# A change to a kernel

A Trainium2 kernel in raw Bass. Each change is traced through the code before it is run; then its result is given, and at the end why.

## The inputs

From the reference program:

~~~python
D_MODEL = 1024
BATCH = 1
SEQ = 1024
DEPTH = 1
CHUNK = 64
Q_BLOCK = 128
SGU_CHUNK = 128
HEAD_DIM = 64
D_ATTN = D_MODEL // 2
N_ATTN_HEADS = D_ATTN // HEAD_DIM
D_SGU = D_MODEL // 2
SGU_GROUP_DIM = 64
N_SGU_GROUPS = D_SGU // SGU_GROUP_DIM
D_MIX = D_ATTN + D_SGU
D_IN = 3 * D_ATTN + N_ATTN_HEADS + 2 * D_SGU
D_FF = -(-8 * D_MODEL // (3 * 256)) * 256
EPS = 1e-6
D_MIX_2 = D_MODEL
SC_WIDTH = D_MIX_2 // 4
SC_GROUPS = 4
SC_KERNEL = 3
GDN_WIDTH = D_MIX_2 // 2
GDN_HEADS = 4
GDN_HEAD_DIM = GDN_WIDTH // GDN_HEADS
GDN_CONV = 4
GDN_CHUNK = 64
SB_WIDTH = D_MIX_2 - SC_WIDTH - GDN_WIDTH
SB_HEADS = 4
SB_HEAD_DIM = SB_WIDTH // SB_HEADS
SB_BLOCK = 128
D_FF_2 = 256 * ((8 * D_MODEL // 3 + 255) // 256)
FFN_CONV = 3
NORM_EPS = 1e-6
SPLIT_SIZES = (SC_WIDTH, SC_WIDTH, SC_WIDTH,
               GDN_WIDTH, GDN_WIDTH, GDN_WIDTH, GDN_WIDTH, GDN_HEADS, GDN_HEADS,
               SB_WIDTH, SB_WIDTH, SB_WIDTH)
_drawn_inputs = setup_inputs
def setup_inputs(seed=0):
    out = dict(first_inputs(seed))
    for name, value in second_inputs(seed + 1).items():
        if name != "x":
            out[name + "_2"] = value
    return out
def setup_inputs(seed=0):
    import zlib
    import numpy as np
    out = dict(_drawn_inputs(seed))
    spreads = {}
    factors = {'sgu_ln_g': 3.972,
     'sgu_ln_b': 8.0,
     'w_gdn_norm_2': 8.0,
     'w_norm_ffn_2': 4.312,
     'w_norm_final_2': 2.784}
    for name, (base, spread) in spreads.items():
        noise = np.random.default_rng([zlib.crc32(name.encode()), seed]).standard_normal(out[name].shape)
        drawn = base * np.exp(spread * noise) if base else spread * noise
        out[name] = __import__('jax').numpy.asarray(drawn.astype(out[name].dtype))
    for name, factor in factors.items():
        out[name] = (out[name] * factor).astype(out[name].dtype)
    return out
~~~

## The kernel

This version passes the check below. Parts that the changes do not touch are left out, as marked.

~~~python
from contextlib import ExitStack
import concourse.bass as bass
from concourse import mybir
ALU = mybir.AluOpType
ACT = mybir.ActivationFunctionType
AX = mybir.AxisListType.X
F32 = mybir.dt.float32
F32R = mybir.dt.float32r
BF16 = mybir.dt.bfloat16
P = 128
S = 1024
D = 1024
NT = S // P
KD = D // P
HALF = 512
# ... lines 16 to 20 left out
RING = 4
FF = 2816
FI = FF // 256
# ... lines 24 to 29 left out
def setup(nc, ctx, a):
    m = Machine()
    m.nc, m.ctx, m.a = nc, ctx, a
    m.at = lambda name, shape, off, dt=F32: nc.alloc_sbuf_tensor_at(name, shape, dt, offset=BASE + int(off * KB))
# ... lines 34 to 38 left out
    m.w_raw = m.at("w_raw", [P, RING, HALF], 96)
    m.w_hi = m.at("w_hi", [P, RING, HALF], 104, F32R)
    m.w_lo = m.at("w_lo", [P, RING, HALF], 112, F32R)
# ... lines 42 to 44 left out
    m.zero = m.at("zero", [P, 1], 206)
    m.eps = m.at("eps", [P, 1], 206.0625)
    m.loaded = [ctx.enter_context(nc.semaphore(f"slice_loaded{u}")) for u in range(RING)]
    m.hi_done = ctx.enter_context(nc.semaphore("slice_hi_done"))
    m.split = ctx.enter_context(nc.semaphore("slice_split"))
    m.used = ctx.enter_context(nc.semaphore("slice_used"))
    m.slices = 0
    m.sem = lambda name: ctx.enter_context(nc.semaphore(name))
# ... lines 53 to 68 left out
def load_first(m, sp, base, source):
    for u in range(RING):
        if base:
            sp.wait_ge(m.split, base + u + 1 - RING)
        dst, src = source(u)
        sp.dma_start(dst, src).then_inc(m.loaded[u], 16)
def split_slices(m, pool, base, count, start=0):
    r0 = base // RING
    with pool.Fori(start // RING, count // RING) as j:
        for u in range(RING):
            split_slice(m, pool, base + RING * j + u, r0 + j, u, False)
def split_slice(m, pool, n, r, u, fresh):
    zeros = m.zero[:, 0:1].to_broadcast([P, HALF])
    if not fresh:
        pool.wait_ge(m.used, n + 1 - RING)
    pool.wait_ge(m.loaded[u], 16 * r + 16)
    pool.tensor_tensor(m.w_hi[:, u, :], m.w_raw[:, u, :], zeros, ALU.add).then_inc(m.hi_done, 1)
    pool.wait_ge(m.hi_done, n + 1)
    pool.tensor_tensor(m.w_lo[:, u, :], m.w_raw[:, u, :], m.w_hi[:, u, :].bitcast(F32),
                       ALU.subtract).then_inc(m.split, 1)
# ... lines 89 to 100 left out
    sem = m.dve_step if name == "dve" else m.act_step
# ... lines 102 to 111 left out
def chunk_products(m, pe, base, chunk, token_major, wait_bank=None):
# ... lines 113 to 138 left out
def first_stage(m, x_sb, zu, zv, v, q, k_, sp_f, csum, sums_dram, w_sT):
# ... lines 140 to 155 left out
    sq_d, rdone, scl = (m.sem(n) for n in ("x_square_dve", "x_rstd_done", "x_scaled_done"))
    turned, t_hi, t_lo = m.sem("x_turned"), m.sem("x_hi"), m.sem("x_lo")
    evac, f_split, f_done, f_evac = m.sem("p1_evac"), m.sem("f_split"), m.sem("f_done"), m.sem("f_evac")
    summed, sums_out = m.sem("gates_summed"), m.sem("gate_sums_out")
# ... lines 160 to 168 left out
    with nc.Block() as block:
        @block.sync
        def _(sp):
# ... lines 172 to 202 left out
        def _(pool):
# ... lines 204 to 216 left out
            zeros = m.zero[:, 0:1].to_broadcast([P, HALF])
# ... lines 218 to 229 left out
        def _(pe):
            def turn(h, k):
                n = 8 * h + k
                pe.wait_ge(scl, 4 * (h + 1))
                if n >= 4:
                    pe.wait_ge(t_lo, n - 3)
                for j in range(4):
                    mm = pe.transpose(m.psum[4 + n % 4][:, j * P:(j + 1) * P], scaled[:, 4 * h + j, k * P:(k + 1) * P], m.ident[:, :])
                mm.then_inc(turned, 1)
# ... lines 239 to 246 left out
            for h in range(2):
                for k in range(KD):
                    if h == 0 and k < 4:
                        turn(0, 4 + k)
                    hi, lo = slice_of(k)
# ... lines 252 to 291 left out
        def _(act):
# ... lines 293 to 357 left out
        def _(dve):
# ... lines 359 to 426 left out
def mix1_stage(m, zu, zv, v, q, k_, sums_dram, w_sT, w_out):
    lead, base = Machine(), m.slices
# ... lines 429 to 480 left out
    def tensor(pe):
# ... lines 482 to 499 left out
        def turn(u, a):
            hp, i = units[u]
            pe.wait_ge(expd, 2 * u + a + 1)
            for g in range(1 + i // 4):
                n = at_group[(u, a, g)]
                if n >= 2:
                    if groups[n - 2][2] == 0:
                        pe.wait_ge(pta, copied(n - 2, "act"))
                    else:
                        pe.wait_ge(ptd, copied(n - 2, "dve"))
                else:
                    pe.wait_ge(sgu_out, 8)
                for j in range(4 * g, min(i + 1, 4 * g + 4)):
                    mm = pe.transpose(m.psum[4 + n % 2][:, (j % 4) * P:(j % 4 + 1) * P],
                                      sc[:, u % 3, a, j * P:(j + 1) * P], m.ident[:, :])
                mm.then_inc(turned, 1)
        def values(hh):
            hp, high = hh // 2, 1 - hh % 2
            u = 4 * hh + 3
            last = at_group[(u, 1, units[u][1] // 4)]
# ... lines 520 to 592 left out
    def vector(dve):
# ... lines 594 to 599 left out
        def score(u):
# ... lines 601 to 603 left out
            if u >= 3:
                last = at_group[(u - 3, 1, units[u - 3][1] // 4)]
# ... lines 606 to 671 left out
    def scalar(act):
# ... lines 673 to 678 left out
        def copies(u, a):
# ... lines 680 to 686 left out
            act.activation(pt[high][a][:, 0:w, (i % 4) * P:(i % 4 + 1) * P],
                           m.psum[4 + n % 2][:, 0:w * P].rearrange("p (j n) -> p j n", n=P),
                           ACT.Copy).then_inc(pta, 1)
        def spread(hh):
# ... lines 691 to 693 left out
            act.activation(rb[:, :], m.psum[7][:, :], ACT.Copy).then_inc(rows_in, 1)
# ... lines 695 to 768 left out
    lead.ready, lead.sums, lead.roots, lead.r_done, lead.hi, lead.lo, lead.scales = ready, sums, roots, r_done, early_hi, early_lo, ra
# ... lines 770 to 774 left out
        self.sem, self.base = sem, 0
def ge(eng, count, n):
    eng.wait_ge(count.sem, count.base + n)
# ... lines 778 to 781 left out
          "acc_in", "acc_added", "tile_done", "in_gain", "final_scaled", "final_stored", "next_hi", "next_lo")
QUADS = 2 * FI
ORDER = (4, 2, 3, 5, 7, 6, 1)
STEPS = [(0, 4), (0, 2), (1, 4), (1, 2), (0, 3), (0, 5), (0, 7), (0, 6), (0, 1), (1, 5), (1, 3), (1, 7), (1, 6), (1, 1)] + \
    [(q, x) for q in range(2, QUADS) for x in ORDER]
AT = {qx: g for g, qx in enumerate(STEPS)}
UP = len(STEPS)
# ... lines 789 to 791 left out
HID_AT = {5: 0, 2: 1, 6: 2, 7: 3, 1: 4, 3: 5, 4: 6}
# ... lines 793 to 795 left out
           1: ((0, 0, ALU.add), (1, 1, ALU.add)), 4: ((1, 0, ALU.add),), 2: ((1, 0, ALU.add),),
           7: ((0, 0, ALU.add),), 6: ((1, 1, ALU.subtract),)}
# ... lines 798 to 806 stand in the diff
    for e in range(UP):
        place.append(RING_UP[e % 6])
        before.append(e - 6 if e >= 6 else None)
        last[place[e]] = e
    low = [RING_UP[(UP + j) % 6] for j in range(6)]
    for j in range(2 * len(UNITS)):
        at = (low[:4] + list(RING_X) + low[4:])[j % 14] if j < 28 else (low[:4] + low[4:] + list(RING_DOWN))[(j - 28) % 12]
# ... lines 814 to 816 left out
        last[at] = UP + j // 2
    return place, before
SLOT, USED_BEFORE = ring_table()
def mlp_counts(m):
    m.mlp = {n: Count(m.sem(n)) for n in COUNTS}
    m.mlp_raw = [Count(m.sem(f"raw_in{p}")) for p in range(LOADS)]
def mlp_stage(m, tag, w_out, lead, load_x, gcol, w_up, w_down, x_sb, conv, gain, store, next_gcol=None, nxt=None):
    nc = m.nc
    base, c0 = m.slices, m.chunks
# ... lines 826 to 829 left out
    PAD = 2
    T = (slice(0, HALF), slice(HALF, S))
    (evac, in_x, in_x2, filled, sq, logd, rdone, scl, turned, x_f, x_hi, x_lo, x_lop, x_dif, x_out,
     summed, whi, wlo, lod, wused, copied, cop, tap, mid, acted, sig, hid, hsd, hid_out,
     in_acc, dn_ev, tdone, in_g, final, stored, t_hi, t_lo) = (m.mlp[n] for n in COUNTS)
    raw_in = m.mlp_raw
    big_hi, big_lo = m.at("big_hi" + tag, [P, 12, HALF], 0, F32R), m.at("big_lo" + tag, [P, 12, HALF], 152, F32R)
    scaled = m.at("scaled" + tag, [P, 4, D], 184)
# ... lines 838 to 844 stand in the diff
    b22 = m.at("b22" + tag, [P, KQ, HALF], 112)
    d6_hi, d6_lo = m.at("d6_hi" + tag, [P, KQ, HALF], 160, F32R), m.at("d6_lo" + tag, [P, KQ, HALF], 168, F32R)
    d6 = m.at("d6" + tag, [P, KQ, HALF], 168)
# ... lines 848 to 854 stand in the diff
    nxt_hi, nxt_lo = m.at("end_hi" + tag, [P, 4, HALF], 168, F32R), m.at("end_lo" + tag, [P, 4, HALF], 176, F32R)
    ss, rs = m.at("mlp_ss" + tag, [P, 3, NT], 200.5), m.at("mlp_rstd" + tag, [P, 3, NT], 200.625)
    x_mid = nc.dram_tensor("x_mid" + tag, [S, D], F32, kind="Internal").ap()
    hid_dram = nc.dram_tensor("hidden_between" + tag, [FI, 7, P, HALF], F32, kind="Internal").ap()
    up_v = w_up.rearrange("(s k p) n -> k p s n", s=2, p=P)
    L = QUADS - 1
# ... lines 861 to 877 left out
    def operand(e):
        if e < UP:
            return STEPS[e][1], 0, W_OP[STEPS[e][1]]
        gi, x, p = UNITS[(e - UP) // 2]
        return (x, 1, (0,)) if (e - UP) % 2 == 0 else (x, 2, D_OP[x])
    sum_number, n = {}, 0
# ... lines 884 to 890 left out
    def pool_lows(u):
        return UP + sum(not both_low(p) for _, _, p in UNITS[:u + 1])
    def dve_lows(u):
        return u + 1 + sum(both_low(p) for _, _, p in UNITS[:u + 1])
    def lows_done(eng, u):
# ... lines 896 to 901 stand in the diff
    def four(ap):
        return ap.rearrange("p (k n) -> p k n", k=KQ)
# ... lines 904 to 913 stand in the diff
        ge(eng, raw_in[q % 2], 64 * (q // 2 + 1))
    def unit_in(eng, u):
        i = u % LOADS
        before = sum(16 * (1 + len(D_OP[UNITS[v][1]][:2])) for v in range(i, u + 1, LOADS))
        ge(eng, raw_in[i], (64 * FI if i < 2 else 0) + before)
# ... lines 919 to 927 left out
    for g_, (q, x) in enumerate(STEPS):
# ... lines 929 to 949 left out
    N = len(UNITS)
    E = UP + end_of(5)
    TAIL = N - BY_TILE
    ADDED = added(6, 3)
# ... lines 954 to 970 left out
    with nc.Block() as block:
        @block.sync
        def _(sp):
            if lead is not None:
                lead.sync(sp)
            for n in range(4 if lead is None else 8, 16):
                u, (k, c) = n % RING, (n // 2, n % 2) if lead is None else (n % 4, n // 4 % 2)
                sp.wait_ge(m.split, base + n + 1 - RING)
                sp.dma_start(m.w_raw[:, u, :], w_out[k * P:(k + 1) * P, c * HALF:(c + 1) * HALF]).then_inc(m.loaded[u], 16)
            def load_up(q, k):
                col = (q % 2) * FF + (q // 2) * 256
                sp.dma_start(w_raw[q % 2][:, k, :, :], up_v[k][:, :, col:col + 256]).then_inc(raw_in[q % 2].sem, 16)
            def store_whole(p):
                ge(sp, hid, 2 * p + 2)
                sp.dma_start(hid_dram[p, HID_AT[3]], mix[:, 2, T[0]]).then_inc(hid_out.sem, 16)
                sp.dma_start(hid_dram[p, HID_AT[4]], mix[:, 3, T[1]]).then_inc(hid_out.sem, 16)
            def store_sums(p):
                ge(sp, hsd, 3 * p + 3)
                sp.dma_start(hid_dram[p, 0:4].rearrange("x p n -> p x n"), hsum[:, :, :]).then_inc(hid_out.sem, 16)
                sp.dma_start(hid_dram[p, HID_AT[1]], hsum1[:, :]).then_inc(hid_out.sem, 16)
            for k in range(KQ):
                sp.wait_ge(m.split, base + 12 + k + 1)
                load_up(0, k)
            sp.wait_ge(m.used, base + 8)
            for k in range(KQ):
                load_up(1, k)
            for q in range(2, QUADS):
# ... lines 998 to 1005 left out
                if q >= 5 and q % 2 and conv:
                    store_sums((q - 5) // 2)
            def load_unit(u):
                gi, x, p = UNITS[u]
                i = u % LOADS
                if u == 0:
# ... lines 1012 to 1047 stand in the diff
            if nxt is None:
                for t in range(NT):
                    put(t)
                ge(sp, stored, 16 * NT)
# ... lines 1052 to 1059 stand in the diff
                nxt.load_small(sp)
                nxt.sync(sp)
        @block.gpsimd
        def _(pool):
            zeros = m.zero[:, 0:1].to_broadcast([P, HALF])
            if lead is not None:
                lead.gpsimd(pool)
            for n in range(4 if lead is None else 8, 16):
                u, r = n % RING, base // RING + n // RING
                hi, lo = place(n)
                pool.wait_ge(m.loaded[u], 16 * r + 16)
                pool.tensor_tensor(hi, m.w_raw[:, u, :], zeros, ALU.add).then_inc(m.hi_done, 1)
                pool.wait_ge(m.hi_done, base + n + 1)
                pool.tensor_tensor(lo, m.w_raw[:, u, :], hi.bitcast(F32), ALU.subtract).then_inc(m.split, 1)
# ... lines 1074 to 1091 left out
            for e in range(9, UP):
                low(e)
# ... lines 1094 to 1101 stand in the diff
        @block.tensor
        def _(pe):
            def turn_half(h, i):
                n, k = 8 * h + i, turn_order(h, i)
                ge(pe, scl, 4 * (h + 1))
# ... lines 1107 to 1117 left out
            for part, c, kk in [(0, c, k) for k in range(KD) for c in range(2)] if lead is None else \
                    [(part, c, kk) for part in range(2) for c in range(2) for kk in range(KP)]:
                n, k = number(part, c, kk), feature(part, kk)
                hi, lo = place(n)
                pe.wait_ge(m.split, base + n + 1)
# ... lines 1123 to 1136 left out
            for c in range(2):
                for part in range(parts):
                    for t in range(4, NT):
                        tok = slice(t * P, (t + 1) * P)
                        ge(pe, evac, 8 * parts if n < 4 else 8 * parts + n - 3)
                        for kk in range(KP):
                            k = feature(part, kk)
                            hi, lo = place(number(part, c, kk))
# ... lines 1145 to 1147 left out
                            if kk % 4 == 3:
                                mm.then_inc(m.used, 1)
# ... lines 1150 to 1179 left out
            def product(e, between=None):
# ... lines 1181 to 1184 left out
                for k in range(KQ):
                    hi, lo = x_op(x, k)
# ... lines 1187 to 1195 left out
                mm.then_inc(wused.sem, 1)
# ... lines 1197 to 1204 left out
            def tile_product(u, t, first_, last_):
                gi, x, p = UNITS[u]
# ... lines 1207 to 1212 left out
                if t == 3:
                    mm.then_inc(wused.sem, 1)
# ... lines 1215 to 1235 left out
            for u in range(TAIL):
                gi, x, p = UNITS[u]
# ... lines 1238 to 1260 left out
            if nxt is not None:
                nxt.tensor(pe, turn_next, t_lo.sem, dn_ev.sem)
# ... lines 1263 to 1276 left out
        def _(act):
# ... lines 1278 to 1283 left out
            def high(e):
# ... lines 1285 to 1287 left out
                elif e < UP:
                    act.wait_ge(m.used, base + (8 if e < 2 or (e < 4) == (lead is not None) and e < 5 else 16))
# ... lines 1290 to 1299 left out
                act.activation(shaped(ring_hi[SLOT[e]][:, :], e), source(e), ACT.Copy).then_inc(whi.sem, 1)
            def corner(q, i, j):
                return raw[:, 2 * (q % 2) + i, PAD + j * HALF:PAD + (j + 1) * HALF]
            def copy_corner(e):
# ... lines 1304 to 1313 left out
                act.activation(corner(q, i, j), m.psum[banks(q)[x]][:, :], ACT.Copy).then_inc(copied.sem, 1)
# ... lines 1315 to 1343 left out
            def head_square(t):
# ... lines 1345 to 1350 left out
                act.dma_start(x_mid[t * P:(t + 1) * P, :], x_sb[:, t, :]).then_inc(x_out.sem, 16)
            def high_x(dst, src):
                act.activation(dst, src, ACT.Copy).then_inc(x_hi.sem, 1)
# ... lines 1354 to 1399 left out
            def first_square(t):
                ge(act, dn_ev, added(5 if t < 4 else 6, t % 4))
                square_rstd(act, 1, t, acc[t // 4][:, t % 4, :], spare[t // 4][:, t % 4, :])
# ... lines 1403 to 1410 left out
            for g_ in range(5, UP + N):
# ... lines 1412 to 1426 left out
                if 0 <= u < N:
                    high(UP + 2 * u)
                    high(UP + 2 * u + 1)
                if g_ == UP + 14:
                    act.preload_act_table_set(LN_EXP)
# ... lines 1432 to 1437 stand in the diff
            if nxt is None:
                for t in range(4, NT):
                    first_square(t)
            else:
# ... lines 1442 to 1455 stand in the diff
        @block.vector
        def _(dve):
# ... lines 1458 to 1467 left out
            def scale_tile(h, j):
# ... lines 1469 to 1472 left out
                dve.tensor_scalar(scaled[:, j, :], x_sb[:, t, :], rs[:, 0, t:t + 1], None, ALU.mult).then_inc(scl.sem, 1)
            def first_half(j):
                ge(dve, x_f, 2 * j + 2)
                dve.tensor_tensor(xt_lo_f[:, KQ + j, T[0]], xf[:, KQ + j, :], xf[:, j, :], ALU.subtract).then_inc(x_dif.sem, 1)
# ... lines 1477 to 1482 left out
            def sum_of(e):
# ... lines 1484 to 1486 left out
                if n >= 3:
# ... lines 1488 to 1490 left out
                    else:
                        lows_done(dve, (before - UP) // 2)
# ... lines 1493 to 1502 stand in the diff
            ge(dve, in_x, 64)
# ... lines 1504 to 1520 left out
            g_ = 0
            for c in range(2):
                for part in range(parts):
                    for t in range(4, NT):
                        dve.wait_ge(m.used, base + (g_ + 1) * (2 // parts))
# ... lines 1526 to 1589 left out
            def taps(q, n):
                r, h = PIECES[n]
                i, c, first = q // 2, 2 * (q % 2) + r, PAD + h * HALF
# ... lines 1593 to 1613 left out
            def sum_hidden(p, n):
# ... lines 1615 to 1620 left out
                elif n == 1:
                    dve.tensor_tensor(hsum[:, 2:4, :], mix[:, 2:4, T[0]], mix[:, 2:4, T[1]], ALU.subtract).then_inc(hsd.sem, 1)
                else:
                    dve.tensor_tensor(hsum1[:, :], mix[:, 2, T[0]], mix[:, 3, T[1]], ALU.add).then_inc(hsd.sem, 1)
# ... lines 1625 to 1629 left out
            def add_tile(gi, t):
                x = DOWN[gi]
                if t < 3:
# ... lines 1633 to 1640 stand in the diff
                        ge(dve, dn_ev, added(gi - 1, 3))
                    dve.tensor_tensor(to, to, m.psum[4 * (1 - gi % 2) + t][:, :], op).then_inc(dn_ev.sem, 1)
            def normed(t):
                ge(dve, rdone, rank[1, t])
                x = acc[t // 4][:, t % 4, :]
                dve.scalar_tensor_tensor(x, x, rs[:, 1, t:t + 1], g[:, :], ALU.mult, ALU.mult).then_inc(final.sem, 1)
            def rescale(t):
                ge(dve, rdone, rank[2, t])
                ge(dve, final, t + 1)
                dve.tensor_scalar(spare[t // 4][:, t % 4, :], acc[t // 4][:, t % 4, :], rs[:, 2, t:t + 1], None,
                                  ALU.mult).then_inc(scl.sem, 1)
            def low_next(n):
                h, k = n // KD, n % KD
                ge(dve, t_hi, n + 1)
                dve.scalar_tensor_tensor(m.xt_lo[:, k, T[h]], m.psum[n % 4][:, :], m.cols[:, next_gcol + k:next_gcol + k + 1],
                                         m.xt_hi[:, k, T[h]].bitcast(F32), ALU.mult, ALU.subtract).then_inc(t_lo.sem, 1)
            add_corner(1)
            add_corner(3)
            for g_ in range(5, UP + N):
# ... lines 1660 to 1680 left out
                if q % 2 and q >= 0 and d == ((6 if q < L else 3) if conv else 2):
                    times(q, 0)
                if conv and q % 2 == 0 and q >= 2 and 4 <= d < 7:
                    sum_hidden(q // 2 - 1, d - 4)
                if conv and q == L and 4 <= d < 7:
# ... lines 1686 to 1692 stand in the diff
                        else:
                            add_tile(gi, 2 * (u - end_of(gi) - 1))
                            add_tile(gi, 2 * (u - end_of(gi) - 1) + 1)
                if g_ in (E + 3, E + 4):
                    if g_ == E + 3:
# ... lines 1698 to 1700 left out
            if nxt is None:
                for t in range(4):
                    add_tile(6, t)
                    normed(4 + t)
            else:
                for t in range(4):
                    rescale(t)
                add_tile(6, 0)
# ... lines 1709 to 1721 stand in the diff
                rescale(7)
                for k in range(4, 2 * KD):
                    low_next(k)
                nxt.vector(dve)
    m.slices += 16
    if nxt is not None:
        m.slices += nxt.slices
        m.chunks += nxt.chunks
    for name, n in (("proj_evac", 16 * parts), ("proj_x", 64), ("proj_x2", 64), ("proj_filled", 8 * parts),
                    ("mlp_square", counts["square"]), ("mlp_log", counts["square"]), ("mlp_rstd_done", counts["square"]),
                    ("mlp_scaled", 16), ("mlp_turned", 32), ("x_read", 12), ("x_high", 28), ("x_low", 17), ("x_low_pool", 12),
# ... lines 1733 to 1739 stand in the diff
        raw_in[i].base += (64 * FI if i < 2 else 0) + sum(16 * (1 + len(D_OP[UNITS[u][1]][:2])) for u in range(i, N, LOADS))
HG = 4
MASKS = 23
def proj2_stage(m, sc, qkv, gz, sqk, sv, gates):
    a, nxt = m.a, Machine()
# ... lines 1745 to 1747 left out
    conv = m.at("conv", [P, 2, S], 184)
# ... lines 1749 to 1758 left out
    NC = len(pieces)
# ... lines 1760 to 1762 left out
    def place(c, n):
# ... lines 1764 to 1766 left out
        if c < 5 and i < 18:
            return qkv[:, i - 6, :]
# ... lines 1769 to 1779 stand in the diff
        base = nxt.base
        sp.wait_ge(f_split, 1)
        sp.dma_start(col8[0:4, 0:1], a["gdn_dt_bias_2"].rearrange("a h -> h a")).then_inc(bias_in, 16)
        sp.dma_start(col8[0:4, 1:2], a["gdn_a_log_2"].rearrange("a h -> h a")).then_inc(bias_in, 16)
        for c, first in [(c, 8 * c) for c in range(1, NC)] + [(NC - 1, 8 * NC)]:
# ... lines 1785 to 1788 left out
            else:
                apart = pieces[c][1][0] - col
                before = apart - 256
                load_slices(m, sp, base, 8 * c, 8, lambda j, u: (
                    m.w_raw[:, u, :].rearrange("p (s n) -> p s n", s=2),
                    w[bass.ds((j * RING + u) * P, P), col - before:col - before + 2 * apart]
                    .rearrange("p (s n) -> p s n", s=2)[:, :, before:apart]))
# ... lines 1796 to 1829 stand in the diff
        pool.memset(mask[:, :], 0.0).then_inc(made, 1)
        pool.memset(lev[:, :, :], 0.0).then_inc(made, 1)
# ... lines 1832 to 1853 left out
    def tensor(pe, turn, t_lo, dn_ev):
        base, c0 = nxt.base, nxt.c0
# ... lines 1856 to 1863 left out
                mm = pe.matmul(m.psum[4 + h][0:8, :], wf_lo[:, k, :], m.xt_hi[:, k, tok], start=False, stop=k == KD - 1)
            mm.then_inc(f_done, 1)
# ... lines 1866 to 1875 stand in the diff
                pe.wait_ge(t_lo, 8 * h + k + 1)
                for n in range(4):
                    bank, col = m.psum[4 + n - 4 * h], slice(n * P, (n + 1) * P)
                    if k == 0 and h == 0:
                        pe.wait_ge(dn_ev, nxt.dn + 4 + n + 1)
                    if k == 0 and h:
                        pe.wait_ge(t_lo, 13 + n)
                    pe.matmul(bank[:, :], hi[:, col], m.xt_hi[:, k, tok], start=k == 0, stop=False)
                    pe.matmul(bank[:, :], hi[:, col], m.xt_lo[:, k, tok], start=False, stop=False)
                    mm = pe.matmul(bank[:, :], lo[:, col], m.xt_hi[:, k, tok], start=False, stop=k == KD - 1)
                    if h and n == 3:
# ... lines 1887 to 1896 stand in the diff
            for j in range(NT):
# ... lines 1898 to 1912 left out
        for c in range(1, NC):
# ... lines 1914 to 1943 left out
            for h in range(2):
                tok = slice(h * HALF, (h + 1) * HALF)
                for k in range(KD):
# ... lines 1947 to 1949 left out
                    pe.wait_ge(m.split, base + 8 * (c + h) + k + 1)
                    for n in range(4):
# ... lines 1952 to 1957 left out
                        if n == 3:
                            mm.then_inc(m.used, 1)
# ... lines 1960 to 1968 left out
    def scalar(act, high_next):
        base, c0 = nxt.base, nxt.c0
# ... lines 1971 to 1977 stand in the diff
        for h in range(2):
            act.wait_ge(f_done, h + 1)
            act.activation(ab[:, h * HALF:(h + 1) * HALF], m.psum[4 + h][0:8, :], ACT.Copy).then_inc(f_evac, 1)
# ... lines 1981 to 1988 left out
        def finish(x):
            act.wait_ge(older, x + 1)
            if order[x][0] == "g":
                act.activation(source(order[x]), conv[:, x % 2, :], ACT.Silu).then_inc(acted, 1)
        x = 0
        for c in range(1, NC):
# ... lines 1995 to 2000 left out
            if c == NC - 1:
                act.preload_act_table_set(LN_EXP)
                for i, n in enumerate(("Gb", "GBb")):
                    act.wait_ge(spread, i + 1)
                    for x in range(2):
                        act.activation(gates[n][:, 4 * x:4 * x + 4, :], m.psum[4 + 2 * i + x][:, :].rearrange("p (c n) -> p c n", n=P),
                                       ACT.Copy).then_inc(spread_out, 1)
            for b in range(NB):
# ... lines 2009 to 2018 left out
                if c == NC - 1 and b == 6:
                    act.wait_ge(m.split, base + 8 * (NC + 1))
# ... lines 2021 to 2024 left out
                elif n == 3:
                    act.wait_ge(m.used, base + 8 * (c + h) + KD)
# ... lines 2027 to 2036 left out
            for job in jobs.get(c, []):
# ... lines 2038 to 2046 left out
                act.activation(conv[:, x % 2, :], source(job), ACT.Identity, scale=tap(job, 0)).then_inc(last_tap, 1)
# ... lines 2048 to 2052 left out
    def vector(dve):
# ... lines 2054 to 2057 left out
        for to in (4, 5):
# ... lines 2059 to 2084 left out
        dve.tensor_copy(m.sel[:, 4:8, :], heads[:, 8:12].unsqueeze(2).to_broadcast([96, 4, P])).then_inc(rows, 1)
# ... lines 2086 to 2095 left out
        for x, job in enumerate(order):
# ... lines 2097 to 2104 left out
            if job[0] == "s":
                dve.wait_ge(older, x + 1)
                y = sc[:, job[1], :]
                dve.tensor_tensor(y, y, conv[:, x % 2, :], ALU.mult).then_inc(sdone, 1)
# ... lines 2109 to 2115 left out
        for x in range(2):
            four = slice(4 * x, 4 * x + 4)
# ... lines 2118 to 2123 left out
        dve.wait_ge(m.bank_done, (NB - 1) * (nxt.c0 + NC - 1) + 1)
        dve.wait_ge(spread_out, 8)
        up, low = slice(0, P // 2), slice(P // 2, P)
        for x in range(2):
            four = slice(4 * x, 4 * x + 4)
            kk = m.psum[6 + x][:, :].rearrange("p (c n) -> p c n", n=P)
            for part in (up, low):
# ... lines 2131 to 2136 stand in the diff
SBD = 64
def program_order(first, slots, level, ends):
    events = [(0, n) for n in first]
# ... lines 2140 to 2147 left out
def delta_stage(m, q_, k_, v_, gates, t_at, sv, svt):
    nc, a = m.nc, m.a
    at = m.at
# ... lines 2151 to 2223 left out
    with nc.Block() as block:
        @block.gpsimd
        def _(pool):
            pool.memset(ones[:, :], 1.0).then_inc(made, 1)
            pool.memset(eps128[:, :], EPS * P).then_inc(made, 1)
            for h in range(HG):
# ... lines 2230 to 2232 left out
                pool.tensor_tensor(XT[:, :, :], LT[:, :, :],
                                   levels[:, 0, :].unsqueeze(1).to_broadcast([P, NT, B]), ALU.mult).then_inc(pool_s, 1)
                for j in LEV[:-1]:
# ... lines 2236 to 2239 left out
                    pool.tensor_tensor(LM[j % 2][:, :, :], LT[:, :, :],
                                       levels[:, j, :].unsqueeze(1).to_broadcast([P, NT, B]), ALU.mult).then_inc(pool_s, 1)
                    if j == 2:
# ... lines 2243 to 2246 left out
                        pool.tensor_tensor(ke[:, :, :], kd[:, h, :, :],
                                           small[:, 8, :].unsqueeze(2).to_broadcast([P, NT, P]), ALU.mult).then_inc(pool_s, 1)
                    elif j == 3:
                        pool_at(pool, h, "ke")
                        pool.tensor_tensor(kd[:, h, :, :], kd[:, h, :, :],
                                           small[:, 9, :].unsqueeze(2).to_broadcast([P, NT, P]), ALU.mult).then_inc(pool_s, 1)
        @block.scalar
        def _(act):
# ... lines 2255 to 2261 left out
            def prepare(h, n):
# ... lines 2263 to 2286 left out
                elif n == "xi":
                    pe_at(act, h, "xi")
                    act.activation(X[:, :, :], blocks(m.psum[6]), ACT.Copy).then_inc(act_s, 1)
# ... lines 2290 to 2298 left out
            for h in range(HG):
                for j, g in SLOT_KEYS:
                    if g == 0:
                        for half_ in (0, 1):
                            pe_at(act, h, f"t{j}{half_}")
                            rows = slice(0, P) if j < 6 else LOWER
                            act.activation(T1[rows, 4 * half_:4 * half_ + 4, :], blocks(m.psum[half_], rows, 2 * P),
                                           ACT.Copy).then_inc(act_s, 1)
# ... lines 2307 to 2319 left out
        def _(dve):
# ... lines 2321 to 2397 left out
            for h in range(HG):
                dve_at(dve, h, "XT")
                for j, g in SLOT_KEYS:
                    four = slice(4 * g, 4 * g + 4)
# ... lines 2402 to 2435 left out
        def _(pe):
# ... lines 2437 to 2561 left out
def read_stage(m, q_, k_, v_, t_at, gz, sc, sqk, svt, first):
# ... lines 2563 to 2570 left out
    zc, sp, acc, A = (m.at(n, [P, 4, HALF], 120 + 8 * i) for i, n in enumerate(("z_capped", "softplus", "later", "weights")))
# ... lines 2572 to 2578 left out
    z_made, summed, added = m.sem("sb_z"), m.sem("sb_summed"), m.sem("sb_added")
# ... lines 2580 to 2583 left out
    L = len(steps)
# ... lines 2585 to 2593 left out
    with nc.Block() as block:
        @block.sync
        def _(sp_):
            load_first(m, sp_, m.slices, first)
        @block.gpsimd
        def _(pool):
# ... lines 2600 to 2628 left out
        def _(pe):
# ... lines 2630 to 2717 left out
        def _(dve):
# ... lines 2719 to 2797 left out
        def _(act):
# ... lines 2799 to 2863 left out
def by_tile(ap):
    return ap.rearrange("(t p) n -> p t n", p=P)
# ... lines 2866 to 2924 left out
~~~

## The check

Each version is built for the chip and then run in the instruction-level simulator with its race detector on. The run must end, and the outputs must be finite and agree with the reference within bounds. A version can fail by a data race, a semaphore race, a deadlock, NaN or inf, wrong values, a read of memory that it has not written, or a refusal by the build. The simulator fills memory that was never written with NaN and refuses most reads of bytes that still belong to an earlier tile.

## Change 1, to the kernel above

~~~diff
--- before.py
+++ after.py
@@ -798,9 +798,11 @@
 CHAINED = (7, 6)
 UNITS = [(gi, x, p) for gi, x in enumerate(DOWN) for p in range(FI)]
 LOADS = 6
+LOAD_AT = ((152, 154, 156), (80, 84, 88), (92, 64, 68), (72, 76, 66), (70, 74, 78), (82, 86, 90))
 RING_UP, RING_DOWN = (0, 4, 16, 20, 8, 12), (24, 28, 184, 188, 192, 196)
 RING_X = tuple(range(32, 64, 4))
 BY_TILE = 5
+EARLY_NEXT = 60
 SPLIT_LOWS = True
 def ring_table():
     place, before, last = [], [], {}
@@ -838,7 +840,7 @@
     ring_hi = {a: m.at(f"ring_hi{a}" + tag, [P, HALF], a, F32R) for a in RING_UP + RING_X + RING_DOWN}
     ring_lo = {a: m.at(f"ring_lo{a}" + tag, [P, HALF], a + 2, F32R) for a in RING_UP + RING_X + RING_DOWN}
     w_raw = [m.at(f"up_raw{i}" + tag, [P, KQ, 2, 256], (96, 152)[i]) for i in range(2)]
-    stage = [m.at(f"operand_sum{i}" + tag, [P, HALF], 176 + 2 * i) for i in range(3)]
+    stage = [m.at(f"operand_sum{i}" + tag, [P, HALF], (176, 158)[i // 3] + 2 * (i % 3)) for i in range(6)]
     xf, xf_r = m.at("x_turned" + tag, [P, KD, HALF], 120), m.at("x_low_sums" + tag, [P, KD, HALF], 120, F32R)
     xt_lo_f = m.at("xt_lo_whole" + tag, [P, KD, S], 64)
     d1_hi, d7_hi = m.at("d1_hi" + tag, [P, KQ, HALF], 104, F32R), m.at("d7_hi" + tag, [P, KQ, HALF], 112, F32R)
@@ -848,7 +850,8 @@
     raw = m.at("hidden_raw" + tag, [P, 4, PAD + S], 183.75)
     mix = m.at("hidden" + tag, [P, 4, S], 136)
     hsum, hsum1 = m.at("hidden_sums" + tag, [P, 4, HALF], 24), m.at("hidden_sum1" + tag, [P, HALF], 201)
-    load = [m.at(f"down_in{i}" + tag, [P, 3, HALF], 96 if i == 0 else 58 + 6 * i) for i in range(LOADS)]
+    load = [[m.at(f"down_in{i}_{j}" + tag, [P, HALF], at) for j, at in enumerate(LOAD_AT[i])] for i in range(LOADS)]
+    load_0 = [m.at(f"down_first{j}" + tag, [P, HALF], 96 + 2 * j) for j in range(3)]
     acc = [m.at(f"acc{i}" + tag, [P, 4, D], (104, 120)[i]) for i in range(2)]
     spare = [m.at(f"scaled_out{i}" + tag, [P, 4, D], (136, 152)[i]) for i in range(2)]
     g = m.at("gain" + tag, [P, D], 201)
@@ -896,6 +899,10 @@
         ge(eng, lod, dve_lows(u))
         ge(eng, wlo, pool_lows(u))
     sum_entry = {n: e for e, n in sum_number.items()}
+    def load_tile(u, j):
+        return (load_0 if u == 0 else load[u % LOADS])[j][:, :]
+    def stage_of(n):
+        return stage[n % 3 + (3 if n >= 5 * QUADS + 9 else 0)][:, :]
     def up_block(q, at):
         s_, i = at
         return w_raw[q % 2][:, :, s_, i * P:(i + 1) * P]
@@ -904,10 +911,10 @@
     def source(e):
         x, side, op = operand(e)
         if e in sum_number:
-            return stage[sum_number[e] % 3][:, :]
+            return stage_of(sum_number[e])
         if e < UP:
             return up_block(STEPS[e][0], op[0])
-        return load[(e - UP) // 2 % LOADS][:, side - 1, :]
+        return load_tile((e - UP) // 2, side - 1)
     def shaped(ap, e):
         return four(ap) if e < UP and e not in sum_number else ap
     def up_in(eng, q):
@@ -1012,36 +1019,41 @@
                     ge(sp, summed, sum_number[AT[L - 1, 1]] + 1)
                     ge(sp, wlo, AT[L - 1, 3] + 1)
                 elif u < LOADS:
-                    ge(sp, wused, AT[L, 5] + 1)
+                    ge(sp, wused, AT[L, (4, 2, 3, 3, 5)[u - 1]] + 1)
                 else:
                     lows_done(sp, u - LOADS)
                 if gi < 2:
                     ge(sp, hid_out, 64 * (p + 1) if gi or p < FI - 1 else 64 * p + 32)
-                sp.dma_start(load[i][:, 0, :], hid_dram[p, HID_AT[x]]).then_inc(raw_in[i].sem, 16)
+                sp.dma_start(load_tile(u, 0), hid_dram[p, HID_AT[x]]).then_inc(raw_in[i].sem, 16)
                 for j, (r, c) in enumerate(D_OP[x][:2]):
-                    sp.dma_start(load[i][:, 1 + j, :], w_down[(2 * p + r) * P:(2 * p + r + 1) * P, T[c]]).then_inc(raw_in[i].sem, 16)
+                    sp.dma_start(load_tile(u, 1 + j), w_down[(2 * p + r) * P:(2 * p + r + 1) * P, T[c]]).then_inc(raw_in[i].sem, 16)
             for u in range(LOADS):
                 load_unit(u)
             store_whole(FI - 2)
             if not conv:
                 store_sums(FI - 2)
-            ge(sp, x_out, 16 * NT)
-            ge(sp, wused, UP)
-            for i in range(2):
-                sp.dma_start(acc[i][:, :, :], by_tile(x_mid[i * HALF:(i + 1) * HALF, :])).then_inc(in_acc.sem, 16)
-            EARLY = FI - 2
-            for u in range(LOADS, EARLY):
+            def load_acc(j):
+                if j:
+                    ge(sp, in_acc, 16 * j)
+                else:
+                    ge(sp, x_out, 16 * NT)
+                    ge(sp, wused, UP)
+                t = j // 2 + 4 * (j % 2)
+                sp.dma_start(acc[j % 2][:, j // 2, :], x_mid[t * P:(t + 1) * P, :]).then_inc(in_acc.sem, 16)
+            for u in range(LOADS, N):
+                if u == FI - 2 and conv:
+                    store_sums(FI - 2)
+                if u == FI - 1:
+                    store_whole(FI - 1)
                 load_unit(u)
-            if conv:
-                store_sums(FI - 2)
-            load_unit(EARLY)
-            store_whole(FI - 1)
-            load_unit(FI - 1)
-            store_sums(FI - 1)
-            for u in range(FI, N):
-                load_unit(u)
-                if u == 2 * FI:
+                if u == FI + 3:
+                    store_sums(FI - 1)
+                if u == 2 * FI + 3:
                     sp.dma_start(g[:, :], gain.rearrange("(a n) -> a n", a=1).to_broadcast([P, D])).then_inc(in_g.sem, 16)
+                if 8 <= u < 24 and u % 2 == 0:
+                    load_acc((u - 8) // 2)
+                if nxt is not None and u == EARLY_NEXT:
+                    nxt.load_first(sp, 0, RING)
             def put(t):
                 ge(sp, final, t + 1)
                 sp.dma_start(store[t * P:(t + 1) * P, :], acc[t // 4][:, t % 4, :]).then_inc(stored.sem, 16)
@@ -1052,8 +1064,7 @@
             else:
                 for t in range(4):
                     put(t)
-                lows_done(sp, N - 1)
-                nxt.load_first(sp)
+                nxt.load_first(sp, RING, KD)
                 for t in range(4, NT):
                     put(t)
                 ge(sp, turned, 24)
@@ -1094,8 +1105,10 @@
             for u in range(N):
                 if not both_low(UNITS[u][2]):
                     low(UP + 2 * u + 1)
+                if nxt is not None and u in (EARLY_NEXT + 4, EARLY_NEXT + 6):
+                    for k in range((u - EARLY_NEXT) - 4, (u - EARLY_NEXT) - 2):
+                        nxt.low_first(pool, k)
             if nxt is not None:
-                lows_done(pool, N - 1)
                 ge(pool, stored, 64)
                 ge(pool, scl, NT + 4)
                 nxt.gpsimd(pool)
@@ -1432,6 +1445,9 @@
                 if g_ in (E + 2, E + 3):
                     first_square(2 * (g_ - E - 2))
                     first_square(2 * (g_ - E - 2) + 1)
+                if nxt is not None and g_ - UP in (EARLY_NEXT - 1, EARLY_NEXT + 1):
+                    for k in range(g_ - UP - EARLY_NEXT + 1, g_ - UP - EARLY_NEXT + 3):
+                        nxt.high_first(act, k)
                 if nxt is not None and g_ in (E + 4, E + 5):
                     second_square(2 * (g_ - E - 4))
                     second_square(2 * (g_ - E - 4) + 1)
@@ -1442,14 +1458,20 @@
                 first_square(4)
                 for n in range(4):
                     high_next(n)
+                first_square(5)
+                ge(act, stored, 64)
+                ge(act, scl, NT + 4)
+                nxt.high_first(act, 4)
                 second_square(4)
-                first_square(5)
+                nxt.high_first(act, 5)
+                first_square(6)
+                nxt.high_first(act, 6)
                 second_square(5)
-                first_square(6)
+                nxt.high_first(act, 7)
+                first_square(7)
                 second_square(6)
-                first_square(7)
                 second_square(7)
-                for n in range(4, KD + 6):
+                for n in range(4, KD + 4):
                     high_next(n)
                 ge(act, stored, 16 * NT)
                 nxt.scalar(act, high_next)
@@ -1493,10 +1515,10 @@
                 source_in(dve, e)
                 if e < UP:
                     q = STEPS[e][0]
-                    dve.tensor_tensor(four(stage[n % 3][:, :]), up_block(q, op[0]), up_block(q, op[1]), op[2]).then_inc(summed.sem, 1)
+                    dve.tensor_tensor(four(stage_of(n)), up_block(q, op[0]), up_block(q, op[1]), op[2]).then_inc(summed.sem, 1)
                 else:
-                    two = load[(e - UP) // 2 % LOADS]
-                    dve.tensor_tensor(stage[n % 3][:, :], two[:, 1, :], two[:, 2, :], op[2]).then_inc(summed.sem, 1)
+                    u = (e - UP) // 2
+                    dve.tensor_tensor(stage_of(n), load_tile(u, 1), load_tile(u, 2), op[2]).then_inc(summed.sem, 1)
             if lead is not None:
                 lead.vector(dve)
                 dve.wait_ge(lead.r_done, 2)
@@ -1633,8 +1655,8 @@
                     ge(dve, tdone, 3 * gi + t + 1)
                 else:
                     ge(dve, wused, UP + end_of(gi) + 1)
-                if gi == 0 and t == 0:
-                    ge(dve, in_acc, 32)
+                if gi == 0:
+                    ge(dve, in_acc, 32 * (t + 1))
                 for i, j, op in CORNERS[x]:
                     to = acc[i][:, t, T[j]]
                     if gi:
@@ -1686,7 +1708,10 @@
                     sum_hidden(FI - 1, d - 4)
                 if not conv and q % 2 and q >= 0 and 3 <= d < 6:
                     sum_hidden(q // 2, d - 3)
-                for gi in range(6):
+                for t in range(4):
+                    if u == (12, 14, 17, 20)[t]:
+                        add_tile(0, t)
+                for gi in range(1, 6):
                     if end_of(gi) + 1 <= u < end_of(gi) + (5 if gi < 5 else 3):
                         if gi < 5:
                             add_tile(gi, u - end_of(gi) - 1)
@@ -1709,13 +1734,13 @@
                 lows_done(dve, N - 1)
                 for k in range(4):
                     low_next(k)
+                add_tile(6, 1)
                 normed(4)
-                add_tile(6, 1)
-                rescale(4)
                 normed(5)
                 add_tile(6, 2)
+                rescale(4)
+                normed(6)
                 rescale(5)
-                normed(6)
                 add_tile(6, 3)
                 rescale(6)
                 normed(7)
@@ -1733,7 +1758,7 @@
                     ("x_differences", 20), ("x_stored", 16 * NT), ("w_sums", SUMS), ("w_high", UP + 2 * N),
                     ("w_low", pool_lows(N - 1)), ("w_low_dve", dve_lows(N - 1)), ("w_used", UP + N), ("corner_copied", 3 * QUADS),
                     ("corner_done", 5 * QUADS), ("silu_done", QUADS), ("hidden_done", QUADS), ("hidden_summed", 3 * FI),
-                    ("hidden_stored", 64 * FI), ("acc_in", 32), ("acc_added", ADDED), ("tile_done", 21), ("in_gain", 16),
+                    ("hidden_stored", 64 * FI), ("acc_in", 128), ("acc_added", ADDED), ("tile_done", 21), ("in_gain", 16),
                     ("final_scaled", NT), ("final_stored", 16 * NT), ("next_hi", 16), ("next_lo", 16)):
         m.mlp[name].base += n
     for i in range(LOADS):
@@ -1769,11 +1794,22 @@
         return sv[:, n - 2, :] if c == 4 else sqk[:, n, :]
     def follow(base, c0, dn, hi, lo):
         nxt.base, nxt.c0, nxt.dn, nxt.hi, nxt.lo = base, c0, dn, hi, lo
-    def load_first(sp):
-        for k in range(KD):
+    def load_first(sp, first, last):
+        for k in range(first, last):
             u = k % RING
             sp.wait_ge(m.split, nxt.base + k + 1 - RING)
             sp.dma_start(m.w_raw[:, u, :], w[k * P:(k + 1) * P, 0:HALF]).then_inc(m.loaded[u], 16)
+    def first_pair(k):
+        u = k % RING
+        return (nxt.hi[:, u, :], nxt.lo[:, u, :]) if k < RING else (m.w_hi[:, u, :], m.w_lo[:, u, :])
+    def high_first(act, k):
+        n = nxt.base + k
+        act.wait_ge(m.loaded[k % RING], 16 * (n // RING) + 16)
+        act.activation(first_pair(k)[0], m.w_raw[:, k % RING, :], ACT.Copy).then_inc(m.hi_done, 1)
+    def low_first(pool, k):
+        hi, lo = first_pair(k)
+        pool.wait_ge(m.hi_done, nxt.base + k + 1)
+        pool.tensor_tensor(lo, m.w_raw[:, k % RING, :], hi.bitcast(F32), ALU.subtract).then_inc(m.split, 1)
     def load_small(sp):
         sp.dma_start(wf[:, :, :], w[:, 2816:2824].rearrange("(k p) n -> p k n", p=P)).then_inc(in_small, 16)
     def sync(sp):
@@ -1796,34 +1832,20 @@
         sp.wait_ge(in_small, 16)
         sp.wait_ge(bias_in, 32)
     def gpsimd(pool):
-        base, zeros = nxt.base, m.zero[:, 0:1].to_broadcast([P, HALF])
+        base = nxt.base
         pool.memset(col8[:, :], 0.0).then_inc(f_split, 1)
         pool.memset(m.later_b[:, :], 0.0).then_inc(f_split, 1)
         pool.wait_ge(f_split, 2)
         pool.affine_select(out=m.later_b[:, :], in_=m.later_b[:, :], compare_op=ALU.is_ge, fill=NEG,
                            base=-1, pattern=[[1, P]], channel_multiplier=-1).then_inc(f_split, 1)
-        for u in range(RING):
-            n = base + u
-            pool.wait_ge(m.used, n + 1 - 2 * RING)
-            split_slice(m, pool, n, n // RING, u, True)
-        for u in range(RING):
-            n = base + RING + u
-            pool.wait_ge(m.used, n + 1 - 2 * RING)
-            pool.wait_ge(m.loaded[u], 16 * (n // RING) + 16)
-            pool.tensor_tensor(nxt.hi[:, u, :], m.w_raw[:, u, :], zeros, ALU.add).then_inc(m.hi_done, 1)
-            pool.wait_ge(m.hi_done, n + 1)
-            pool.tensor_tensor(nxt.lo[:, u, :], m.w_raw[:, u, :], nxt.hi[:, u, :].bitcast(F32),
-                               ALU.subtract).then_inc(m.split, 1)
+        for k in range(RING, KD):
+            low_first(pool, k)
         pool.wait_ge(in_small, 16)
         pool.tensor_tensor(wf_hi[:, :, :], wf[:, :, :], m.zero[:, 0:1].unsqueeze(2).to_broadcast([P, KD, 8]),
                            ALU.add).then_inc(f_split, 1)
         pool.wait_ge(f_split, 4)
         pool.tensor_tensor(wf_lo[:, :, :], wf[:, :, :], wf_hi[:, :, :].bitcast(F32), ALU.subtract).then_inc(f_split, 1)
-        for u in range(RING):
-            n = base + 2 * RING + u
-            pool.wait_ge(m.used, n + 1 - 2 * RING)
-            split_slice(m, pool, n, n // RING, u, True)
-        split_slices(m, pool, base, 8 * (NC + 1), 12)
+        split_slices(m, pool, base, 8 * (NC + 1), 8)
         level_masks(pool)
     def level_masks(pool):
         made, mask, lev, eye = gates["made"], gates["mask"], gates["lev"], gates["eye"]
@@ -1866,10 +1888,7 @@
         for h in range(2):
             tok = slice(h * HALF, (h + 1) * HALF)
             for k in range(KD):
-                if k < RING:
-                    hi, lo = m.w_hi[:, k, :], m.w_lo[:, k, :]
-                else:
-                    hi, lo = nxt.hi[:, k - RING, :], nxt.lo[:, k - RING, :]
+                hi, lo = first_pair(k)
                 if h == 0 and k < 4:
                     turn(0, 4 + k)
                 pe.wait_ge(m.split, base + k + 1)
@@ -1887,10 +1906,13 @@
                         mm.then_inc(m.used, 1)
                     elif k == KD - 1:
                         mm.then_inc(m.bank_done, 1)
-                if h == 0 and k >= 4:
-                    turn(1, 2 * (k - 4))
-                    turn(1, 2 * (k - 4) + 1)
+                if h == 0 and k >= 5:
+                    for j in ((0,), (1, 2), (3,))[k - 5]:
+                        turn(1, j)
             gates_of(h)
+            if h == 0:
+                for j in range(4, KD):
+                    turn(1, j)
         def gate_columns():
             pe.wait_ge(rows, 3)
             pe.wait_ge(evac, 2 * NB)
@@ -1971,7 +1993,7 @@
         for x in range(NB):
             h, n = x // 4, x % 4
             if x == 1:
-                for j in range(KD + 6, 2 * KD):
+                for j in range(KD + 4, 2 * KD):
                     high_next(j)
             wait_chunk_bank(m, act, base, c0, x)
             act.activation(place(0, n)[:, h * HALF:(h + 1) * HALF], m.psum[4 + n - 4 * h][:, :], ACT.Copy).then_inc(evac, 1)
@@ -2131,6 +2153,7 @@
                 dve.tensor_tensor(gates["LT"][part, four, :], kk[part, :, part], GBb[part, four, part], ALU.mult)
             dve.tensor_tensor(gates["LQ"][up, four, :], kk[up, :, low], GBb[up, four, low], ALU.mult).then_inc(head, 1)
     nxt.follow, nxt.load_first, nxt.load_small = follow, load_first, load_small
+    nxt.high_first, nxt.low_first = high_first, low_first
     nxt.sync, nxt.gpsimd, nxt.tensor, nxt.scalar, nxt.vector = sync, gpsimd, tensor, scalar, vector
     nxt.slices, nxt.chunks = 8 * (NC + 1), NC
     return nxt
~~~

### Trace

**1. Hunks in order.**
- Constants: `LOAD_AT`, `EARLY_NEXT = 60`.
- `stage`: three more 2 KiB tiles at 158, 160 and 162.
- `load`: single tiles at `LOAD_AT`; `load_0` at 96..102 for unit 0.
- `load_tile`, `stage_of`, `source`: addressing of these tiles.
- SP: units 1..5 wait on `(4, 2, 3, 3, 5)`; `acc` arrives in eight DMAs on `in_acc`; stores and gain move; `nxt.load_first(sp, 0, RING)` at u = 60, slices 4..7 after `put(0..3)`; `lows_done(sp, N - 1)` goes.
- Pool: `low_first` 0..3 after units 64 and 66; `lows_done(pool, N - 1)` goes.
- Act: `high_first` 0..3 in the loop, 4..7 between squares; squares reordered; `high_next` split at `KD + 4`.
- DVE: sums through `stage_of`; `in_acc` per tile; `add_tile(0, t)` at u = 12, 14, 17, 20; tail reordered.
- `acc_in` base becomes 128.
- Next stage: `first_pair`, `split_slices(..., 8)`, PE turns moved past `gates_of(0)`.

**2. Do the early unit loads hit live low parts?** `xt_lo_f` is at 64 with 4 KiB per k. Unit 1 takes 80, 84, 88: k = 4..6, first half. `first_half` writes that block as a difference, and the `(1, 0)` block serves product 4, the wait used. Unit 2 takes 92, 64, 68 after product 2; units 3 and 4 take the rest of the first block and 66, 70, 74, 78 after product 3; unit 5 takes 82, 86, 90 after product 5. `ORDER` is 4, 2, 3, 5, so the waits are monotone. The operand table is left out, but the printed differences fit.

**3. Load slot 0 and the new stage.** `load[0]` at 152..158 is first written for unit 6, after `lows_done(sp, 0)`, past the last reads of `w_raw[1]` (152..160). `stage[3..5]` (158..164) crosses `d6_hi` at 160. If a sum falls on each unit of gi = 0, n = 5·22+9 = 119 belongs to unit 9. SP issues unit 9 after `load_acc(0)`, hence after `ge(sp, wused, UP)`, and DVE's sum needs that load. `d6_hi` is dead by then.

**4. acc loading.** j = 0, 1 fill token tiles 0 and 4; j = 2, 3 tiles 1 and 5; j = 6, 7 tiles 3 and 7. Each issue first waits `16 * j`, so only one is in flight. DVE waits 32, 64, 96, 128. Tile 3 at u = 20 needs SP at u = 22, which needs the lows of unit 16. The base of 128 is 8·16.

**5. Moved stores.** Unit 9 waits 640 after whole 9 and sums 9; unit 10 waits 672 after whole 10; unit 21 waits 704, and sums 10 are issued at u = 14. The gain at 201 follows u = 25, past that 704 wait, so `hsum1` has been read.

**6. Early next slices.** The DMA into `m.w_raw` (96..104) at u = 60 follows `lows_done(sp, 54)`, so `load_0` and `w_raw[0]` are finished. `nxt_lo` (176..184) covers the old stages, whose last use was n = 118; the chain is SP wait, `loaded`, `high_first`, `hi_done`, `low_first`. Pool at u = 64 takes k = 0, 1 and at u = 66 takes k = 2, 3, matching Act at 59 and 61. `hi_done` is incremented by Act for base..base+7 and by Pool only after `low_first(7)` has waited for base+8.

**7. Slices 4..7 and later.** They go to `m.w_hi` (104..112) and `m.w_lo` (112..120), which are `acc[0]`. Act and Pool both wait `stored` 64 and `scl` NT+4. `split_slices` from 8 waits `used` n+1-4: for n = base+8 that is base+5, the second-half use of k = 4, the same tile. That count is right.

**8. PE reorder.** `turn(1, 0..3)` matches `high_next` 8..11 before `nxt.scalar`, and turns 4..7 match 12..15 at x = 1. `gates_of(0)` writes bank 4, evacuated at x = 0 before Act blocks. Its exact waits are left out. `rank` is filled in omitted lines; neither supports a verdict.

**9. Does `stored` ≥ 64 still name the first four puts?** `put` has `ge(sp, final, t + 1)` and then a DMA with `.then_inc(stored.sem, 16)`. All eight puts share that semaphore.

Before the change, SP went `put(0..3)`, `load_first(sp)`, `put(4)`. Slice k = 4 waited for `m.split` at base+1. Pool made that increment in `nxt.gpsimd`, after its own `ge(pool, stored, 64)`. So `put(4)` could be issued only after the wait for 64 had passed.

After the change, `load_first(sp, RING, KD)` waits `split` base+1..base+4. These come from `low_first` 0..3 in Pool's unit loop at u = 64 and 66, before Pool's `ge(pool, stored, 64)`. The gate no longer implies that `stored` reached 64.

**10. Does `final` restore the order?** `put(4)` needs `final` 5, which is `normed(4)`. DVE's path to it: `rescale(0..3)`, `add_tile(6, 0)`, `low_next(0..3)`, `add_tile(6, 1)`, then `rdone` for `first_square(4)`. Act makes that square, and `high_next(0..3)`, before its new `ge(act, stored, 64)`, which follows `first_square(5)`. No printed wait on `stored` lies on this path. The omitted body of `high_next` is not seen; its target is the turned activations, not `acc`.

**11. Consequence.** `put(3)` may be in flight when `put(4)` is issued. The Trainium skill's DMA page states that completion is not FIFO per issuing engine, that each engine's completion adds to the semaphore, and that two DMAs in flight on one semaphore can pass a wait early. Puts 0..2 give 48; increments of put 4 can supply the remaining 16 with put 3 partly landed. Both `ge(act, stored, 64)` and `ge(pool, stored, 64)` can be met by the wrong increments. Act would then write `m.w_hi` over `acc[0]`, and Pool `m.w_lo` over its later tiles, while put 3 still reads bytes at 116..120.

**12. Weighing.** Buffer moves, counts and block order close. The lost ordering between `put(4)` and the wait for 64 is structural. The memory overlap it permits depends on timing, while the ambiguous wait is visible on any schedule to a detector that tracks order. The forecast is a semaphore race on `stored`, with a data race on `acc[0]` as its shadow.

Verdict before the run: it fails with a semaphore race (chance of passing: 17 in 100).

### Result

The version failed with a semaphore race.

~~~text
SemaphoreRace: SP (I-2857) increments semaphore 196:final_stored from 64 to 80 and is not ordered after Pool (I-3879)'s wait for it >= 64, which can be met by SP (I-2841) (incremented it to 16), SP (I-2843) (incremented it to 32), SP (I-2845) (incremented it to 48), SP (I-2847) (incremented it to 64) and also by SP (I-2843) (incremented it to 32), SP (I-2845) (incremented it to 48), SP (I-2847) (incremented it to 64) and this update: on hardware the wait may pass after either.
~~~

## Trying a fix

Steps 9 to 11 found this: SP's I-2857, taking `final_stored` from 64 to 80, is `put(4)`, unordered against Pool I-3879's wait for 64. The repair must order `put(4)` after `put(0..3)` land; one SP wait serves Pool's and Act's waits and keeps the early slices.

~~~diff
--- before.py
+++ after.py
@@ -1066,4 +1066,5 @@
                     put(t)
                 nxt.load_first(sp, RING, KD)
+                ge(sp, stored, 64)
                 for t in range(4, NT):
                     put(t)
~~~

Only four puts are issued before SP's wait, so 64 means all four landed, and every later increment is ordered after those that Pool and Act count. SP issues slices 4..7 first, so `high_first` 4..7 need nothing behind the new wait, and puts 0..3 need no later SP work: no cycle shows. No count or space changes. The remaining risk is a second fault in left-out waits around the moved buffers or PE turns. Chance of passing: 77 in 100.

The patched version passed the check.

The patched version passed the simulator's check; it was not run on a chip. The added wait cures the fault: it orders `put(4)` to `put(7)` after all four earlier stores, so it also covers Act's wait, which the message does not name. It gives up issuing `put(4)` while those stores are in flight, and keeps every part of the change. No run tested the other hunks alone. No other printed place needs this mend. The word "must" in the try is too strict: ordering `put(4)` after Pool's and Act's waits would also have removed the race.

## Why change 1 failed

The rule that decides: where several DMAs share a semaphore, the increment of a DMA that a wait for at least a count did not count must be ordered after the wait, or after the increments that it counted. Before the change, `low_first`'s predecessor in `nxt.gpsimd` gave the first, through `split`; the patch gives the second. On a chip (not run), the waits could pass early, but the printed writes of `m.w_hi` and `m.w_lo` would still follow the stores' reads of `acc[0]`. They wait, directly or through `hi_done`, for slices 4 to 7 to land, and SP issues those loads after puts 0 to 3 on the same queue. By the Trainium skill's DMA page both kinds of 128-partition transfer run on all 16 engines, and within one ring a later packet's write comes after an earlier packet's read. The places of `col8` and `m.later_b`, which Pool writes after its wait, are left out, so harm there cannot be judged.

The trace in hindsight. Steps 9 and 10 decided it and hold: step 9 asked which puts `stored` at 64 stands for, and step 10 found that `final` gives no order. Step 11's extension to Act's wait was not reported by the failing run, but follows from the same printed lines. The data race on `acc[0]` in steps 11 and 12 was not reported either, and step 11 is wrong on it: it left out the wait on `m.loaded` in `high_first`, behind which those writes come after the stores' reads. Step 2 leaned on a left-out operand table and step 8 on unseen waits; the patched version's pass supports these for the simulator only.

To carry over. When work is moved earlier across engines, list which waits the moved increments used to follow: here `split` carried the order of Pool's `stored` wait before the next store. Where several DMAs share a semaphore, a DMA that a threshold does not count must be ordered after the wait, or after the increments that the wait counts.
